# A change to a kernel

A Trainium2 kernel in Tile. Each change is traced through the code before it is run; then its result is given, and at the end why.

## The inputs

From the reference program:

~~~python
D_MODEL = 1024
BATCH = 1
SEQ = 256
DEPTH = 2
HEAD_DIM = 64
ATTN_HEADS = 8
ATTN_WIDTH = ATTN_HEADS * HEAD_DIM
GLA_HEADS = 4
GLA_DK = 64
GLA_DV = 128
GLA_K_WIDTH = GLA_HEADS * GLA_DK
GLA_V_WIDTH = GLA_HEADS * GLA_DV
GLA_GATE_RANK = 16
GLA_TAU = 16.0
GLA_CHUNK = 64
MIX_WIDTH = ATTN_WIDTH + GLA_V_WIDTH
IN_WIDTH = 3 * ATTN_WIDTH + 2 * GLA_K_WIDTH + 2 * GLA_V_WIDTH + GLA_GATE_RANK
D_FF = -(-8 * D_MODEL // (3 * 256)) * 256
ROPE_THETA = 500000.0
ROPE_DIM = HEAD_DIM // 4
DILATED_PATTERNS = ((128, 1), (512, 4), (2048, 16))
N_PATTERNS = len(DILATED_PATTERNS)
N_KEYS = DILATED_PATTERNS[0][0] // DILATED_PATTERNS[0][1] + 1
Q_BLOCK = 128
RMS_EPS = 1e-6
kernel_name = "hymba_dilated_gla_hybrid"
F32 = jnp.float32
_drawn_inputs = setup_inputs
def setup_inputs(seed: int = 0) -> dict:
    key = jax.random.key(seed)
    ks = jax.random.split(key, 16)
    L, D = DEPTH, D_MODEL
    def nrm(k, shape, fan_in):
        return jax.random.normal(k, shape, F32) * (fan_in ** -0.5)
    def gain(k, shape):
        return 1.0 + 0.05 * jax.random.normal(k, shape, F32)
    return {
        "x": jax.random.normal(ks[0], (BATCH, SEQ, D), F32),
        "mix_pre_norm": gain(ks[1], (L, D)),
        "mix_post_norm": gain(ks[2], (L, D)),
        "ffn_pre_norm": gain(ks[3], (L, D)),
        "ffn_post_norm": gain(ks[4], (L, D)),
        "w_in": nrm(ks[5], (L, D, IN_WIDTH), D),
        "gla_w_gate_up": nrm(ks[6], (L, GLA_GATE_RANK, GLA_K_WIDTH), GLA_GATE_RANK),
        "gla_b_gate": 0.1 * jax.random.normal(ks[7], (L, GLA_K_WIDTH), F32),
        "gla_out_norm": gain(ks[8], (L, GLA_V_WIDTH)),
        "attn_out_norm": gain(ks[9], (L, ATTN_WIDTH)),
        "w_out": nrm(ks[10], (L, MIX_WIDTH, D), MIX_WIDTH),
        "w_gate": nrm(ks[11], (L, D, D_FF), D),
        "w_up": nrm(ks[12], (L, D, D_FF), D),
        "w_down": nrm(ks[13], (L, D_FF, D), D_FF),
    }
def setup_inputs(seed=0):
    import zlib
    import numpy as np
    out = dict(_drawn_inputs(seed))
    spreads = {}
    factors = {}
    for name, (base, spread) in spreads.items():
        noise = np.random.default_rng([zlib.crc32(name.encode()), seed]).standard_normal(out[name].shape)
        drawn = base * np.exp(spread * noise) if base else spread * noise
        out[name] = __import__('jax').numpy.asarray(drawn.astype(out[name].dtype))
    for name, factor in factors.items():
        out[name] = (out[name] * factor).astype(out[name].dtype)
    return out
~~~

## The kernel

This version passes the check below. Parts that the changes do not touch are left out, as marked.

~~~python
import heapq
from contextlib import ExitStack
import numpy as np
import concourse.bacc as bacc
import concourse.bass as bass
import concourse.tile as tile
from concourse import mybir
from concourse._compat import with_exitstack
from concourse.bass_utils import run_bass_kernel_spmd
from concourse.masks import make_identity
F32 = mybir.dt.float32
R32 = mybir.dt.float32r
I32 = mybir.dt.int32
BF16 = mybir.dt.bfloat16
AF = mybir.ActivationFunctionType
ALU = mybir.AluOpType
PSUM = bass.MemoryType.PSUM
P = 128
S = 256
D = 1024
L = 2
H = 8
HD = 64
AW = 512
GH = 4
GDK = 64
GDV = 128
RANK = 16
CH = 64
IN_W = 3088
DFF = 2816
ROPE = 16
TAU = 16.0
EPS = 1e-6
NEG = -1e30
LEVELS = (16, 8, 4, 2, 1)
FF_CHUNKS = (512, 512, 512, 512, 384, 384)
NW = 9
NRAW = 4
NWARM = 4
UNITS0 = [(n, j) for n in ("aq", "ak", "gr", "gv", "av") for j in range(2)]
UNITS1 = [("gqk", 0), ("aq", 0), ("gqk", 1), ("aq", 1)] + UNITS0[2:]
BANKS = {"mm": 2, "tp": 2, "ac": 4}
SEM = 0.2
class Engine:
    def __init__(self, clock, name, eng):
        self.clock, self.name, self.eng = clock, name, eng
    def __getattr__(self, op):
        f = getattr(self.eng, op)
        def call(*args, **kw):
            aps = [a for a in args if isinstance(a, bass.AP)]
            ins = aps[1:] + [kw[k] for k in ("bias", "scale") if isinstance(kw.get(k), bass.AP)]
            outs = aps[:1]
            if isinstance(kw.get("accum_out"), bass.AP):
                outs.append(kw["accum_out"])
            elif op == "tensor_tensor_reduce":
                outs.append(ins.pop())
            if op == "matmul" and not kw.get("start"):
                ins.append(aps[0])
            self.clock.note(self.name, self.cost(op, aps, kw), ins, outs)
            return f(*args, **kw)
        return call
    def cost(self, op, aps, kw):
        n = 1
        for d in aps[0].shape[1:] if aps else ():
            n *= d
        if op in ("matmul", "transpose"):
# ... lines 68 to 70 left out
            if aps[1].dtype == R32:
                return max(n / 2400.0 + 0.003, cols / 1200.0)
            return 0.034 if n <= 32 else 2 * max(n / 1200.0, 0.4 * cols / 1200.0)
        if op == "dma_start":
            return n * 4 * aps[0].shape[0] / 360e3
# ... lines 76 to 83 left out
        if self.name == "Pool":
            return 0.55 if op == "tensor_tensor" else 0.1 + n / 960.0
        extra = 0.062 if op == "scalar_tensor_tensor" and len(aps) > 3 else 0.0
        return 0.068 + n / 960.0 + extra
class Clock:
    def __init__(self, nc):
        self.at = dict.fromkeys(("PE", "Act", "DVE", "Pool", "DMA"), 0.0)
        self.idle = 0.0
        self.queue = 0.5
# ... lines 93 to 96 left out
        self.slots = {}
# ... lines 98 to 100 left out
        self.count = 0
        self.pe = Engine(self, "PE", nc.tensor)
        self.act = Engine(self, "Act", nc.scalar)
        self.dve = Engine(self, "DVE", nc.vector)
        self.pool = Engine(self, "Pool", nc.gpsimd)
        self.dma = Engine(self, "DMA", nc.sync)
    @staticmethod
    def span(ap):
        pitch = ap.ap[0][0] or 1
        lo = ap.offset % pitch if pitch > 1 else ap.offset
        hi = lo + 1 + sum(abs(st) * (n - 1) for st, n in ap.ap[1:])
        return ap.tensor.name, lo, hi
    def ready(self, *aps):
        t = 0.0
        for ap in aps:
            name, lo, hi = self.span(ap)
            for l, h, e in self.writes.get(name, ()):
                if l < hi and lo < h:
                    t = max(t, e)
        return t
    def note(self, eng, cost, ins, outs):
        start = self.at[eng] if eng != "DMA" else 0.0
        for ap in outs:
            start = max(start, self.free.get(ap.tensor.name, 0.0))
        for ap in ins:
            r = self.ready(ap)
            start = max(start, r if eng == "PE" and ap in outs else r + SEM)
        if eng == "DMA":
            self.queue = max(self.queue, start, self.now()) + 0.47
# ... lines 130 to 137 left out
        self.at[eng] = end
        for b in banks:
            self.port[b] = (eng, end)
        for ap in ins + outs:
            self.last[ap.tensor.name] = end
        for ap in outs:
            name, lo, hi = self.span(ap)
            w = self.writes.setdefault(name, [])
            w[:] = [x for x in w if not (lo <= x[0] and x[1] <= hi)]
            w.append((lo, hi, end + (1.0 if eng == "DMA" else 0.0)))
    def tile(self, pool, shape, dtype, tag, bufs, name):
        slots = self.slots.setdefault(tag, [])
        free = 0.0
        while len(slots) >= bufs:
            done = [t for t in slots if t not in self.open]
            if done:
                t = min(done, key=lambda t: self.last.get(t, 0.0))
                slots.remove(t)
                free = self.last.get(t, 0.0) + SEM
                yield free
            else:
                yield self.now() + 0.1
        t = pool.tile(shape, dtype, tag=tag, bufs=bufs, name=name)
        slots.append(t.tensor.name)
        self.free[t.tensor.name] = free
        self.open.add(t.tensor.name)
        return t
    def close(self, *tiles):
        for t in tiles:
            self.open.discard(t.tensor.name)
    def after(self, new, old):
        self.free[new.tensor.name] = self.last.get(old.tensor.name, 0.0) + SEM
    def now(self):
        return max(self.at["PE"], self.idle)
    def spawn(self, gen, wake=0.0):
        self.count += 1
        heapq.heappush(self.tasks, (wake, self.count, gen))
    def settle(self):
        while True:
            for p in self.pumps:
                p()
            if not self.tasks or self.tasks[0][0] > self.now():
                return
            _, _, gen = heapq.heappop(self.tasks)
            wake = next(gen, None)
            if wake is not None:
                self.spawn(gen, wake)
    def run(self, main):
        for wake in main:
            while True:
                self.settle()
                if wake <= self.now():
                    break
                self.idle = min([wake, self.now() + 0.2] + [t[0] for t in self.tasks[:1]])
                self.idle = max(self.idle, self.now())
        while self.tasks:
            self.idle = max(self.now(), self.tasks[0][0])
            self.settle()
@with_exitstack
def trunk(ctx: ExitStack, tc: tile.TileContext, io: dict):
    nc = tc.nc
    const = ctx.enter_context(tc.tile_pool(name="const", bufs=1))
    wpool = ctx.enter_context(tc.tile_pool(name="wpool", bufs=NW))
    sb = ctx.enter_context(tc.tile_pool(name="sb", bufs=2))
    ps = ctx.enter_context(tc.tile_pool(name="ps", bufs=2, space=PSUM))
    ctx.enter_context(tc.manual_schedule())
    ck = Clock(nc)
    pe, act, dve, pool, dma, close = ck.pe, ck.act, ck.dve, ck.pool, ck.dma, ck.close
    def at(*aps):
        return ck.ready(*aps) + SEM
    def soon(*aps):
        return ck.ready(*aps) - 0.3
    def bank(tag, name):
        t = yield from ck.tile(ps, [P, 512], F32, tag, BANKS[tag], name)
        ck.port[t.tensor.name] = ("", 0.0)
        return t
    def t2(name):
        return ck.tile(sb, [P, 512], F32, "t2", 5, name)
    def wide(name):
        return ck.tile(sb, [P, D], F32, "wide", 2, name)
    def small(name, n=1):
        return sb.tile([P, n], F32, tag="small", bufs=20, name=name)
    queue = []
    def add(key, srcs, rows, n, g=None):
        step = max(1, 1056 // n)
        for k0 in range(0, rows, step):
            queue.append((key, k0, min(step, rows - k0), n, srcs, g))
    for l in range(L):
        w_in, w_out = io["w_in"][l], io["w_out"][l]
        add((l, "gqk"), [w_in[:, 1536:2048], w_in[:, 3072:3088]], 8, 528, 2 * l)
        for name, c0 in (("aq", 0), ("ak", 512), ("gr", 2560), ("gv", 2048), ("av", 1024)):
            add((l, name), [w_in[:, c0:c0 + 512]], 8, 512, 2 * l)
        add((l, "wo_g"), [w_out[512:1024, :]], 4, 1024)
        add((l, "wo_a"), [w_out[0:512, :]], 4, 1024)
        f0 = 0
        for c, fw in enumerate(FF_CHUNKS):
            add((l, "gate", c), [io["w_gate"][l][:, f0:f0 + fw]], 8, fw, 2 * l + 1)
            add((l, "up", c), [io["w_up"][l][:, f0:f0 + fw]], 8, fw, 2 * l + 1)
            if c:
                add((l, "down", c - 1), [io["w_down"][l][f0 - FF_CHUNKS[c - 1]:f0, :]],
                    FF_CHUNKS[c - 1] // P, 1024)
            f0 += fw
        last = len(FF_CHUNKS) - 1
        add((l, "down", last), [io["w_down"][l][f0 - FF_CHUNKS[last]:f0, :]],
            FF_CHUNKS[last] // P, 1024)
    where = {}
    for i, q in enumerate(queue):
        where.setdefault(q[0], []).append(i)
    raws, parts = [], []
    uses = [0] * len(queue)
    freed = [False] * len(queue)
    lows = [0]
    def load_next():
        key, k0, kk, n, srcs, g = queue[len(raws)]
        raw = wpool.tile([P, kk, n], F32, tag="raw", bufs=NRAW, name="raw")
        if len(raws) >= NRAW:
            ck.after(raw, raws[-NRAW])
        step = 1 if not raws else kk
        for k in range(0, kk, step):
            c0 = 0
            for src in srcs:
                w = src.shape[1]
                r0 = (k0 + k) * P
                dma.dma_start(raw[:, k:k + step, c0:c0 + w],
                              src[r0:r0 + step * P, :].rearrange("(k p) n -> p k n", p=P))
                c0 += w
        raws.append(raw)
    def split_next():
        key, k0, kk, n, srcs, g = queue[len(parts)]
        raw = raws[len(parts)]
        hi = wpool.tile([P, kk, n], R32, tag="wh", name="wh")
        lo = wpool.tile([P, kk, n], R32, tag="wl", name="wl")
        if len(parts) >= NW:
            for new, old in zip((hi, lo), parts[-NW]):
                ck.after(new, old)
        parts.append((hi, lo))
        ranges = [slice(0, kk)] if g is None else [slice(k, k + 1) for k in range(kk)]
        def run():
            for i, r in enumerate(ranges):
                gk = None if g is None else gcol[:, g * 8 + k0 + i:g * 8 + k0 + i + 1]
                yield ck.ready(raw[:, r, :]) - 0.1
                act.activation(hi[:, r, :], raw[:, r, :], AF.Copy, scale=1.0 if g is None else gk)
                yield soon(hi[:, r, :])
                if g is None:
                    dve.tensor_tensor(lo, raw, hi.bitcast(F32), op=ALU.subtract)
                else:
                    dve.scalar_tensor_tensor(lo[:, r, :], raw[:, r, :], gk,
                                             hi[:, r, :].bitcast(F32),
                                             op0=ALU.mult, op1=ALU.subtract)
            lows[0] += 1
        ck.spawn(run(), ck.now())
    def pump():
        while len(raws) < len(queue) and len(raws) < lows[0] + NRAW:
            load_next()
        i = len(parts)
        if (i < len(raws) and (i < NW or freed[i - NW]) and ck.ready(raws[i]) <= ck.now() + 0.2
                and ck.at["Act"] <= ck.now() + 0.5):
            split_next()
    def project(key, xt, outs, first=True, last=True, col_outer=False, only=None):
        idx = where[key]
        steps = []
        for i in idx:
            _, k0, kk, n, _, _ = queue[i]
            for k in range(kk):
                for o in range(len(outs)):
                    steps.append((o if col_outer else 0, i, k0, k, o))
        if col_outer:
            steps.sort()
        nk = sum(queue[i][2] for i in idx)
        cols, c = [], 0
        for o in outs:
            cols.append(slice(c, c + o.shape[-1]))
            c += o.shape[-1]
        if only is not None:
            steps = [t for t in steps if t[1] == idx[only]]
        left = {i: queue[i][2] * len(outs) for i in idx}
        for _, i, k0, k, o in steps:
            while lows[0] <= i:
                yield ck.now() + 0.2
            hi, lo = parts[i]
            xh, xl = xt[k0 + k]
            w_h, w_l = hi[:, k, cols[o]], lo[:, k, cols[o]]
            yield at(w_h, w_l, xh, xl)
            f = first and k0 + k == 0
            e = last and k0 + k == nk - 1
            pe.matmul(outs[o], xh, w_h, start=f, stop=False)
            pe.matmul(outs[o], xh, w_l, start=False, stop=False)
            pe.matmul(outs[o], xl, w_h, start=False, stop=e)
            left[i] -= 1
            if left[i] == 0:
                uses[i] += 1
                freed[i] = uses[i] == 2
    def gain(src, n, tag, bufs):
        t = sb.tile([P, n], F32, tag=tag, bufs=bufs, name=tag)
        dma.dma_start(t, bass.AP(tensor=src.tensor, offset=src.offset, ap=[[0, P], [1, n]]))
        return t
    gains = []
    for l in range(L):
        gains += [io["mix_post_norm"][l], io["ffn_post_norm"][l]]
    gtiles = {}
    def load_gain(i):
        if i < len(gains):
            gtiles[i] = gain(gains[i], D, "gain", 1)
    def rstd_of(parts_, n):
        v = small("var", n)
        if len(parts_) == 1:
            dve.tensor_scalar(v, parts_[0], EPS, None, op0=ALU.add)
        else:
            dve.scalar_tensor_tensor(v, parts_[0], EPS, parts_[1], op0=ALU.add, op1=ALU.add)
        r = small("rstd", n)
        pool.tensor_tensor(r, v, nhalf[:, :n], op=ALU.pow)
        return r
    def transpose_pe(src, t0, m, tp):
        for i in range(m):
            pe.transpose(tp[:, i * P:(i + 1) * P], src[:, (t0 + i) * P:(t0 + i + 1) * P], ident)
        return tp.rearrange("p (k t) -> p k t", t=P)[:, :m, :]
    def transpose_split(src, t0, m, j, name):
        hi = yield from ck.tile(sb, [P, 4, P], R32, f"xt{j}", 6, f"xh_{name}")
        lo = yield from ck.tile(sb, [P, 4, P], R32, f"xt{j}", 6, f"xl_{name}")
        tp = yield from bank("tp", f"tp_{name}")
        yield at(src[:, t0 * P:(t0 + m) * P])
        tv = transpose_pe(src, t0, m, tp)
        yield soon(tp)
        act.activation(hi[:, :m, :], tv, AF.Copy)
        dve.tensor_tensor(lo[:, :m, :], tv, hi[:, :m, :].bitcast(F32), op=ALU.subtract)
        close(tp)
        return [(hi[:, i, :], lo[:, i, :]) for i in range(m)]
    def close_x(xt):
        for hi, lo in xt:
            close(hi, lo)
    def pre_norm(j, out):
        xt = []
        for i in range(2):
            part = yield from transpose_split(h[j], 4 * i, 4, j, "x")
            xt += part
        out[j] = xt
        junk = yield from ck.tile(sb, [P, D], BF16, "t2", 5, "sq")
        yield soon(h[j])
        ms = small("ms")
        act.activation(junk, h[j], AF.Square, scale=1.0 / 32.0, accum_out=ms)
        close(junk)
        yield soon(ms)
        out[2][j] = rstd_of([ms], 1)
    def post_norm(j, banks, gi, then):
        g = gtiles[gi]
        ms, ts = [], []
        for i in range(2):
            t = yield from t2("pn")
            junk = yield from t2("sq")
            yield soon(banks[i])
            m = small("msh")
            act.activation(junk, banks[i], AF.Square, scale=1.0 / 32.0, accum_out=m)
            dve.tensor_tensor(t, banks[i], g[:, i * 512:(i + 1) * 512], op=ALU.mult)
            close(junk, banks[i])
            ms.append(m)
            ts.append(t)
        yield soon(*ms)
        r = rstd_of(ms, 1)
        yield soon(r)
        for i in range(2):
            c = slice(i * 512, (i + 1) * 512)
            dve.scalar_tensor_tensor(h[j][:, c], ts[i], r, h[j][:, c], op0=ALU.mult, op1=ALU.add)
            close(ts[i])
            if then is None:
                dma.dma_start(io["out"][0, j * P:(j + 1) * P, c], h[j][:, c])
        if j == 1:
            load_gain(gi + 1)
        if then is not None:
            yield from then
    def mixer(l, xin, xout):
        gi = 2 * l
        st = [dict() for _ in range(2)]
        mixed = [[None] * 8 for _ in range(2)]
        gup = sb.tile([RANK + 1, 256], F32, tag="gup", bufs=1, name="gup")
        g_attn = g_gla = None
        def row_gains():
            nonlocal g_gla
            dma.dma_start(gup[0:RANK, :], io["gla_w_gate_up"][l])
            dma.dma_start(gup[RANK:RANK + 1, :], io["gla_b_gate"][l:l + 1, :])
            g_gla = gain(io["gla_out_norm"][l], AW, "ghead", 1)
        def attn_gain():
            nonlocal g_attn
            g_attn = gain(io["attn_out_norm"][l], AW, "ghead", 1)
        def copy_out(src, j, t):
            while j not in xin[2]:
                yield ck.now() + 0.1
            yield soon(src, xin[2][j])
            act.activation(t, src, AF.Copy, scale=xin[2][j])
        def rows(hd):
            return slice((hd % 2) * GDK, (hd % 2 + 1) * GDK)
        def col(hd, t0):
            return (hd // 2) * P + t0
        def gla(j, qk):
            s = st[j]
            qks = yield from ck.tile(sb, [P, 529], F32, "qks", 1, "qks")
            pool.memset(qks[:, 528:529], 1.0)
            for i in range(2):
                yield from copy_out(qk[i][:, :264], j, qks[:, i * 264:(i + 1) * 264])
                close(qk[i])
            ltp = yield from bank("tp", "ltp")
            tp = yield from bank("tp", "tp_gqk")
            kq = yield from ck.tile(sb, [P, 512], F32, "kq", 2, "kq")
            yield at(qks)
            pe.transpose(ltp[0:RANK + 1, 0:P], qks[:, 512:529], ident)
            for i, c in enumerate((2, 3, 0, 1)):
                pe.transpose(tp[:, i * P:(i + 1) * P], qks[:, c * P:(c + 1) * P], ident)
            close(qks)
            lowt = sb.tile([RANK + 1, P], F32, tag="lowt", bufs=2, name="lowt")
            dve.tensor_copy(lowt, ltp[0:RANK + 1, 0:P])
            dve.tensor_copy(kq[:, 0:256], tp[:, 0:256])
            act.activation(kq[:, 256:512], tp[:, 256:512], AF.Copy, scale=GDK ** -0.5)
            close(ltp, tp)
            zb = yield from bank("tp", "z")
            yield at(lowt)
            for p in range(2):
                pe.matmul(zb[:, p * P:(p + 1) * P], gup[:, p * P:(p + 1) * P], lowt,
                          start=True, stop=True)
            z = zb[:, 0:256]
            e = sb.tile([P, 256], F32, tag="lsig", bufs=1, name="lsig")
# ... lines 457 to 463 left out
            b = yield from ck.tile(sb, [P, 256], F32, "decay", 1, "decay")
            dve.tensor_tensor_scan(b, scanm, e, 0.0, op0=ALU.mult, op1=ALU.add)
            b3 = b.rearrange("p (a t) -> p a t", t=P)
            exs = [None, None]
# ... lines 468 to 470 left out
            def ex(i):
                return exs[i // 4][:, i % 4, :]
            order = (32,) + LEVELS
            for i, ll in enumerate(order):
# ... lines 475 to 480 left out
                dve.tensor_tensor(ev[:, :, 1, :], bv[:, :, 1, :], ref, op=ALU.subtract)
                yield ck.at["DVE"] - 0.3
            yield soon(exs[0])
            act.activation(exs[0], exs[0], AF.Exp, scale=1.0 / TAU)
# ... lines 485 to 491 left out
            if j == 0:
                dve.tensor_tensor(xa[:, :, 0:CH], e64[:, :, 0:CH],
                                  bl1.to_broadcast([P, 2, CH]), op=ALU.add)
                dve.tensor_tensor(xa[:, :, CH:P], bl1.to_broadcast([P, 2, CH]),
                                  b3[:, :, CH:P], op=ALU.subtract)
            else:
                dve.tensor_copy(xa[:, :, 0:CH], b3[:, :, 0:CH])
                dve.tensor_tensor(xa[:, :, CH:P], b3[:, :, CH:P],
                                  bl0.to_broadcast([P, 2, CH]), op=ALU.add)
            close(b)
            yield soon(exs[1])
# ... lines 503 to 511 left out
            cross = sb.tile([P, 256], F32, tag=f"cross{j}", bufs=1, name=f"cross{j}")
# ... lines 513 to 556 left out
            dg = sb.tile([P, 2, 2, 32], F32, tag="dg", bufs=1, name="dg")
            pool.memset(dg, 0.0)
            if j == 1:
                s["pab"] = sb.tile([P, GH, P], F32, tag="pab", bufs=1, name="pab")
# ... lines 561 to 586 left out
        def gla_out(j, gv):
            s = st[j]
            t = sb.tile([P, 512], F32, tag="gv", bufs=2, name="gv")
# ... lines 590 to 612 left out
            dve.tensor_tensor(on, ob, s["gate"], op=ALU.mult)
# ... lines 614 to 622 left out
        def gate_of(j, gr):
            x = yield from t2("grs")
            e = sb.tile([P, 512], F32, tag="gate", bufs=2, name="gate")
# ... lines 626 to 641 left out
        kt = sb.tile([P, 4, 2 * P], F32, tag="kt", bufs=1, name="kt")
        def roped_t(j, src, dst):
# ... lines 644 to 650 left out
            a = sb.tile([P, H, ROPE], F32, tag="ra", bufs=1, name="ra")
            c = sb.tile([P, H, ROPE], F32, tag="rc", bufs=1, name="rc")
# ... lines 653 to 664 left out
        def attn_q(j, src):
            qt = sb.tile([P, 4, P], F32, tag="qt", bufs=2, name="qt")
            yield from roped_t(j, src, qt)
            st[j]["qt"] = qt
        def attn_k(j, src):
# ... lines 670 to 682 left out
            def one_group(gi, heads):
                sc = yield from bank("ac", "score")
                yield at(s["qt"], kt)
                for i, hd in enumerate(heads):
                    r = slice((hd % 2) * HD, (hd % 2 + 1) * HD)
                    pe.matmul(sc[:, i * nk:(i + 1) * nk], s["qt"][r, hd // 2, :],
                              kt[r, hd // 2, 0:nk], start=True, stop=True)
                pr = yield from ck.tile(sb, [P, 512], F32, "prob", 2, "prob")
                yield soon(sc)
                for i, hd in enumerate(heads):
                    c = slice(i * nk, (i + 1) * nk)
                    one = slice(hd, hd + 1)
                    dve.tensor_tensor_reduce(pr[:, c], sc[:, c], lc, -HD ** -0.5, -4.0 * NEG,
                                             ALU.add, ALU.min, nm[:, one])
                close(sc)
                for i, hd in enumerate(heads):
# ... lines 699 to 701 left out
                    act.activation(pr[:, c], pr[:, c], AF.Exp, bias=nm[:, one], scale=-1.0,
                                   accum_out=rs[:, one])
                tp = yield from bank("tp", "tp_prob")
                yield at(pr)
                for i in range(4):
                    pe.transpose(tp[:, i * P:(i + 1) * P], pr[:, i * P:(i + 1) * P], ident)
                close(pr)
                pt = yield from ck.tile(sb, [P, 512], F32, "ptile", 6, "ptile")
                yield soon(tp)
                if gi % 2:
                    dve.tensor_copy(pt, tp)
                else:
                    act.activation(pt, tp, AF.Copy)
                close(tp)
                for i, hd in enumerate(heads):
                    s["pts"][hd] = (pt, i * (j + 1))
            for gi, heads in enumerate(groups):
                ck.spawn(one_group(gi, heads), ck.now())
        def attn_v(j, src):
            s = st[j]
            t = sb.tile([P, 512], F32, tag="av", bufs=2, name="av")
            yield from copy_out(src, j, t)
            close(src)
            s["av"] = t
            ob = yield from bank("ac", "att_o")
            nb = j + 1
            for hd in range(H):
                while hd not in s["pts"]:
                    yield ck.now() + 0.1
                pt, i = s["pts"][hd]
                yield at(pt, t)
                c = slice(hd * HD, (hd + 1) * HD)
                for m in range(nb):
                    pe.matmul(ob[:, c], pt[:, (i + m) * P:(i + m + 1) * P],
                              st[m]["av"][:, c], start=(m == 0), stop=(m == nb - 1))
            close(*[pt for pt, _ in s["pts"].values()])
            ri = small("rinv", H)
# ... lines 739 to 753 left out
            yield soon(r)
            dve.tensor_scalar(on, on, r, None, op0=ALU.mult)
            mixed[j][0:4] = yield from transpose_split(on, 0, 4, j, "a")
            close(on)
        task = {"gqk": gla, "aq": attn_q, "ak": attn_k, "gr": gate_of, "gv": gla_out, "av": attn_v}
        def go(gen):
            ck.spawn(gen, ck.now())
        def pair_bank():
            a = yield from bank("mm", "gqk0")
            b = yield from bank("ac", "gqk1")
            return [a, b]
        def first_pair():
            outs = {}
            for part in range(4):
                for j in range(2):
                    while xin[j] is None:
                        yield ck.now() + 0.2
                    if j not in outs:
                        outs[j] = yield from pair_bank()
                    yield from project((l, "gqk"), xin[j], [o[:, :264] for o in outs[j]],
                                       only=part)
            for j in range(2):
                go(gla(j, outs[j]))
        def unit(name, j):
            while xin[j] is None:
                yield ck.now() + 0.2
            if name == "gqk":
                outs = yield from pair_bank()
                yield from project((l, name), xin[j], [o[:, :264] for o in outs])
                go(gla(j, outs))
            else:
                pb = yield from bank("mm", name)
                yield from project((l, name), xin[j], [pb])
                if name == "av":
                    close_x(xin[j])
                go(task[name](j, pb))
        if l:
            act.preload_act_table_set("natural_log_exp_and_others")
        row_gains()
        if l == 0:
            yield from first_pair()
        for name, j in UNITS1 if l else UNITS0:
            yield from unit(name, j)
        for j in range(2):
            bk = []
            for i in range(2):
                o = yield from bank("ac", f"wo{i}")
                bk.append(o)
            for part, lo in (("wo_g", 4), ("wo_a", 0)):
                while mixed[j][lo] is None:
                    yield ck.now() + 0.2
                yield from project((l, part), mixed[j][lo:lo + 4], bk, first=(lo == 4),
                                   last=(lo == 0))
                close_x(mixed[j][lo:lo + 4])
            go(post_norm(j, bk, gi, pre_norm(j, xout)))
    def ffn(l, xin, xout):
        gi = 2 * l + 1
        nch = len(FF_CHUNKS)
        acc = [None, None]
        hid = {}
        sgs = {}
        loaded = []
        def gate(c, j):
            while xin[j] is None:
                yield ck.now() + 0.2
            fw = FF_CHUNKS[c]
            gb = yield from bank("mm", "gate_ps")
            yield from project((l, "gate", c), xin[j], [gb[:, :fw]])
            ck.spawn(silu(c, j, gb), ck.now())
        def silu(c, j, gb):
            fw = FF_CHUNKS[c]
            sg = yield from t2("sg")
            while j not in xin[2]:
                yield ck.now() + 0.1
            yield soon(gb, xin[2][j])
            if not loaded:
                act.preload_act_table(AF.Silu)
                loaded.append(1)
            act.activation(sg[:, :fw], gb[:, :fw], AF.Silu, scale=xin[2][j])
            close(gb)
            sgs[c, j] = sg
        def up(c, j):
            fw = FF_CHUNKS[c]
            ub = yield from bank("mm", "up_ps")
            yield from project((l, "up", c), xin[j], [ub[:, :fw]])
            if c == nch - 1:
                close_x(xin[j])
            ck.spawn(hidden(c, j, ub), ck.now())
        def hidden(c, j, ub):
            m = FF_CHUNKS[c] // P
            while (c, j) not in sgs:
                yield ck.now() + 0.1
            sg = sgs[c, j]
            yield soon(ub, sg)
            dve.scalar_tensor_tensor(sg[:, :m * P], ub[:, :m * P], xin[2][j], sg[:, :m * P],
                                     op0=ALU.mult, op1=ALU.mult)
            close(ub)
            hid[c, j] = yield from transpose_split(sg, 0, m, j, "h")
            close(sg)
        def down(c, j):
            if acc[j] is None:
                acc[j] = []
                for i in range(2):
                    o = yield from bank("ac", f"dn{j}{i}")
                    acc[j].append(o)
            while (c, j) not in hid:
                yield ck.now() + 0.2
            yield from project((l, "down", c), hid[c, j], acc[j], first=(c == 0),
                               last=(c == nch - 1), col_outer=(c == nch - 1))
            close_x(hid[c, j])
        for c in range(nch):
            if c == 0:
                seq = [(gate, 0), (up, 0), (gate, 1), (up, 1)]
            else:
                seq = [(gate, 0), (gate, 1), (up, 0), (up, 1)]
            for part, j in seq:
                yield from part(c, j)
            if 0 < c < nch - 1:
                for j in range(2):
                    yield from down(c - 1, j)
        for j in range(2):
            yield from down(nch - 2, j)
            yield from down(nch - 1, j)
            then = pre_norm(j, xout) if l + 1 < L else None
            ck.spawn(post_norm(j, acc[j], gi, then), ck.now())
    act.preload_act_table_set("natural_log_exp_and_others")
    warm = sb.tile([P, P], F32, tag="kt", bufs=1, name="warm")
    dve.memset(warm, 0.0)
    nhalf = const.tile([P, 4], F32, name="nhalf")
    ident = const.tile([P, P], F32, name="ident")
    make_identity(nc, ident)
    pool.memset(nhalf, -0.5)
    gla_pt = []
    for j in range(2):
        t = const.tile([P, GH, P], F32, name=f"gla_pt{j}")
        pool.memset(t, 0.0)
        gla_pt.append(t)
    logc = const.tile([P, 3, P], F32, name="logc")
    rope = const.tile([P, 2, 2, ROPE], F32, name="rope")
    scanm = const.tile([P, 2 * P], F32, name="scanm")
    gmask = const.tile([P, len(LEVELS) + 1, 32], I32, name="gmask")
    h = [const.tile([P, D], F32, name=f"h{j}") for j in range(2)]
    grow = sb.tile([32, P], F32, tag="kq", bufs=2, name="grow")
    gcol = const.tile([P, 32], F32, name="gcol")
    for n in range(4):
        src = io[("mix_pre_norm", "ffn_pre_norm")[n % 2]][n // 2]
        dma.dma_start(grow[8 * n:8 * n + 8, :], src.rearrange("(k p) -> k p", p=P))
    for i in range(2):
        c = slice(i * 512, (i + 1) * 512)
        dma.dma_start(h[0][:, c], io["x"][0, 0:P, c])
        if i == 0:
            load_next()
    dma.dma_start(h[1], io["x"][0, P:2 * P, :])
    for _ in range(3):
        load_next()
    def start():
        wps = yield from bank("ac", "warm")
        for _ in range(NWARM):
            pe.matmul(wps[:, :P], warm, warm, start=True, stop=True)
        tp = yield from bank("tp", "tp_gain")
        yield at(grow)
        pe.transpose(tp[:, 0:32], grow, ident[0:32, 0:32])
        act.activation(gcol, tp[:, 0:32], AF.Copy)
        close(tp)
        ck.pumps.append(pump)
        for j in range(2):
            ck.spawn(pre_norm(j, xt), ck.now())
        yield at(h[0][:, 0:512]) + 1.0
        for _ in range(NWARM):
            pe.matmul(wps[:, :P], warm, warm, start=True, stop=True)
        close(wps)
        yield 20.0
        for t, name in ((rope, "rope"), (scanm, "scanm"), (logc, "logc"), (gmask, "gmask")):
            dma.dma_start(t, io[name])
        yield 60.0
        load_gain(0)
    xt = [None, None, {}]
    ck.spawn(start())
    def main():
        x = xt
        for l in range(L):
            xf = [None, None, {}]
            yield from mixer(l, x, xf)
            x = [None, None, {}]
            yield from ffn(l, xf, x)
    ck.run(main())
def tables():
    t = np.arange(S)
    dist = t[:, None] - t[None, :]
    mult = ((dist >= 0) & (dist <= 128)).astype(np.float64)
    mult += (dist >= 0) & (dist % 4 == 0) & (dist <= 512)
    mult += (dist >= 0) & (dist % 16 == 0) & (dist <= 2048)
    lc = np.where(mult > 0, 8.0 * np.log(np.maximum(mult, 1.0)), NEG).astype(np.float32)
    logc = np.stack([lc[:P, :P], lc[P:, :P], lc[P:, P:]], axis=1)
    half = ROPE // 2
    inv = np.float32(500000.0) ** (-(np.arange(half, dtype=np.float32) * np.float32(2.0))
                                   / np.float32(ROPE))
    ang = t.astype(np.float32)[:, None] * inv.astype(np.float32)[None, :]
    cos, sin = np.cos(ang), np.sin(ang)
    rope = np.stack([np.concatenate([cos, cos], 1), np.concatenate([-sin, sin], 1)], axis=1)
    rope = rope.reshape(2, P, 2, ROPE).transpose(1, 0, 2, 3).astype(np.float32)
    scanm = np.ones((P, 2 * P), np.float32)
    scanm[:, ::CH] = 0.0
    s = np.arange(32)[:, None]
    u = np.arange(32)[None, :]
    ms = [(s // (2 * ll) == u // (2 * ll)) & (s % (2 * ll) < ll) & (u % (2 * ll) >= ll)
          for ll in LEVELS] + [s == u]
    gmask = np.tile(np.stack(ms, axis=1), (4, 1, 1)).astype(np.int32)
    return {"logc": logc, "rope": rope, "scanm": scanm, "gmask": gmask}
def kernel(**inputs):
    arrays = {k: np.ascontiguousarray(np.asarray(v)) for k, v in inputs.items()}
    arrays.update({k: np.ascontiguousarray(v) for k, v in tables().items()})
    nc = bacc.Bacc("TRN2", target_bir_lowering=False, num_devices=1)
    io = {}
    for k, v in arrays.items():
        io[k] = nc.dram_tensor(k, v.shape, mybir.dt.from_np(v.dtype), kind="ExternalInput").ap()
    io["out"] = nc.dram_tensor("out_0_dram", arrays["x"].shape, F32, kind="ExternalOutput").ap()
    with tile.TileContext(nc) as tc:
        trunk(tc, io)
    if not nc.is_finalized():
        nc.finalize()
    r = run_bass_kernel_spmd(nc, [arrays], core_ids=[0])
    return r.results[0]["out_0_dram"]
~~~

## The check

Each version is built for the chip and then run in the instruction-level simulator with its race detector on. The run must end, and the outputs must be finite and agree with the reference within bounds. A version can fail by a data race, a semaphore race, a deadlock, NaN or inf, wrong values, a read of memory that it has not written, or a refusal by the build. The simulator fills memory that was never written with NaN and refuses most reads of bytes that still belong to an earlier tile. Tile gives a tile its slot at its first write; tiles of one tag take their slots in the order in which the code first writes them, while other ready work may be reordered; a deadlock over slots is found when the kernel is built.

## Change 1, to the kernel above

~~~diff
--- before.py
+++ after.py
@@ -37,8 +37,9 @@
 FF_CHUNKS = (512, 512, 512, 512, 384, 384)
 NW = 9
 NRAW = 4
-NWARM = 4
-UNITS0 = [(n, j) for n in ("aq", "ak", "gr", "gv", "av") for j in range(2)]
+NWARM = (6, 2)
+NSTEP = 3
+UNITS0 = [(n, j) for n in ("gqk", "ak", "gr", "gv", "av") for j in range(2)]
 UNITS1 = [("gqk", 0), ("aq", 0), ("gqk", 1), ("aq", 1)] + UNITS0[2:]
 BANKS = {"mm": 2, "tp": 2, "ac": 4}
 SEM = 0.2
@@ -224,15 +225,18 @@
             queue.append((key, k0, min(step, rows - k0), n, srcs, g))
     for l in range(L):
         w_in, w_out = io["w_in"][l], io["w_out"][l]
-        add((l, "gqk"), [w_in[:, 1536:2048], w_in[:, 3072:3088]], 8, 528, 2 * l)
-        for name, c0 in (("aq", 0), ("ak", 512), ("gr", 2560), ("gv", 2048), ("av", 1024)):
-            add((l, name), [w_in[:, c0:c0 + 512]], 8, 512, 2 * l)
+        for name in ("gqk", "aq", "ak", "gr", "gv", "av") if l else ("aq", "gqk", "ak", "gr", "gv", "av"):
+            if name == "gqk":
+                add((l, name), [w_in[:, 1536:2048], w_in[:, 3072:3088]], 8, 528, l)
+            else:
+                c0 = {"aq": 0, "ak": 512, "gr": 2560, "gv": 2048, "av": 1024}[name]
+                add((l, name), [w_in[:, c0:c0 + 512]], 8, 512, l)
         add((l, "wo_g"), [w_out[512:1024, :]], 4, 1024)
         add((l, "wo_a"), [w_out[0:512, :]], 4, 1024)
         f0 = 0
         for c, fw in enumerate(FF_CHUNKS):
-            add((l, "gate", c), [io["w_gate"][l][:, f0:f0 + fw]], 8, fw, 2 * l + 1)
-            add((l, "up", c), [io["w_up"][l][:, f0:f0 + fw]], 8, fw, 2 * l + 1)
+            add((l, "gate", c), [io["w_gate"][l][:, f0:f0 + fw]], 8, fw, L + l)
+            add((l, "up", c), [io["w_up"][l][:, f0:f0 + fw]], 8, fw, L + l)
             if c:
                 add((l, "down", c - 1), [io["w_down"][l][f0 - FF_CHUNKS[c - 1]:f0, :]],
                     FF_CHUNKS[c - 1] // P, 1024)
@@ -252,7 +256,7 @@
         raw = wpool.tile([P, kk, n], F32, tag="raw", bufs=NRAW, name="raw")
         if len(raws) >= NRAW:
             ck.after(raw, raws[-NRAW])
-        step = 1 if not raws else kk
+        step = 1 if len(raws) < NSTEP else kk
         for k in range(0, kk, step):
             c0 = 0
             for src in srcs:
@@ -315,6 +319,8 @@
             while lows[0] <= i:
                 yield ck.now() + 0.2
             hi, lo = parts[i]
+            while xt[k0 + k] is None:
+                yield ck.now() + 0.1
             xh, xl = xt[k0 + k]
             w_h, w_l = hi[:, k, cols[o]], lo[:, k, cols[o]]
             yield at(w_h, w_l, xh, xl)
@@ -354,8 +360,8 @@
     def transpose_split(src, t0, m, j, name):
         hi = yield from ck.tile(sb, [P, 4, P], R32, f"xt{j}", 6, f"xh_{name}")
         lo = yield from ck.tile(sb, [P, 4, P], R32, f"xt{j}", 6, f"xl_{name}")
+        yield at(src[:, t0 * P:(t0 + m) * P])
         tp = yield from bank("tp", f"tp_{name}")
-        yield at(src[:, t0 * P:(t0 + m) * P])
         tv = transpose_pe(src, t0, m, tp)
         yield soon(tp)
         act.activation(hi[:, :m, :], tv, AF.Copy)
@@ -371,6 +377,15 @@
             part = yield from transpose_split(h[j], 4 * i, 4, j, "x")
             xt += part
         out[j] = xt
+        yield from row_factor(j, out)
+    def first_x(j, out):
+        out[j] = [None] * 8
+        for i in range(2):
+            part = yield from transpose_split(h[j], 4 * i, 4, j, "x")
+            out[j][4 * i:4 * i + 4] = part
+        yield 11.0
+        yield from row_factor(j, out)
+    def row_factor(j, out):
         junk = yield from ck.tile(sb, [P, D], BF16, "t2", 5, "sq")
         yield soon(h[j])
         ms = small("ms")
@@ -410,8 +425,9 @@
         mixed = [[None] * 8 for _ in range(2)]
         gup = sb.tile([RANK + 1, 256], F32, tag="gup", bufs=1, name="gup")
         g_attn = g_gla = None
-        def row_gains():
+        def row_gains(wake):
             nonlocal g_gla
+            yield wake
             dma.dma_start(gup[0:RANK, :], io["gla_w_gate_up"][l])
             dma.dma_start(gup[RANK:RANK + 1, :], io["gla_b_gate"][l:l + 1, :])
             g_gla = gain(io["gla_out_norm"][l], AW, "ghead", 1)
@@ -769,11 +785,10 @@
                     while xin[j] is None:
                         yield ck.now() + 0.2
                     if j not in outs:
-                        outs[j] = yield from pair_bank()
-                    yield from project((l, "gqk"), xin[j], [o[:, :264] for o in outs[j]],
-                                       only=part)
+                        outs[j] = yield from bank("mm", "aq")
+                    yield from project((l, "aq"), xin[j], [outs[j]], only=part)
             for j in range(2):
-                go(gla(j, outs[j]))
+                go(attn_q(j, outs[j]))
         def unit(name, j):
             while xin[j] is None:
                 yield ck.now() + 0.2
@@ -789,12 +804,18 @@
                 go(task[name](j, pb))
         if l:
             act.preload_act_table_set("natural_log_exp_and_others")
-        row_gains()
         if l == 0:
+            go(row_gains(9.0))
             yield from first_pair()
+        else:
+            go(row_gains(0.0))
         for name, j in UNITS1 if l else UNITS0:
             yield from unit(name, j)
+        while "p" not in st[1]:
+            yield ck.now() + 0.2
         for j in range(2):
+            while mixed[j][4] is None:
+                yield ck.now() + 0.2
             bk = []
             for i in range(2):
                 o = yield from bank("ac", f"wo{i}")
@@ -893,38 +914,48 @@
     scanm = const.tile([P, 2 * P], F32, name="scanm")
     gmask = const.tile([P, len(LEVELS) + 1, 32], I32, name="gmask")
     h = [const.tile([P, D], F32, name=f"h{j}") for j in range(2)]
-    grow = sb.tile([32, P], F32, tag="kq", bufs=2, name="grow")
-    gcol = const.tile([P, 32], F32, name="gcol")
-    for n in range(4):
-        src = io[("mix_pre_norm", "ffn_pre_norm")[n % 2]][n // 2]
-        dma.dma_start(grow[8 * n:8 * n + 8, :], src.rearrange("(k p) -> k p", p=P))
-    for i in range(2):
+    gcol = const.tile([P, 4 * 8], F32, name="gcol")
+    def grow_of(name, t):
+        dma.dma_start(t, io[name].rearrange("l (k p) -> (l k) p", p=P))
+        return t
+    def load_x(j, i):
         c = slice(i * 512, (i + 1) * 512)
-        dma.dma_start(h[0][:, c], io["x"][0, 0:P, c])
-        if i == 0:
-            load_next()
-    dma.dma_start(h[1], io["x"][0, P:2 * P, :])
-    for _ in range(3):
+        dma.dma_start(h[j][:, c], io["x"][0, j * P:(j + 1) * P, c])
+    load_x(0, 0)
+    grow = grow_of("mix_pre_norm", sb.tile([16, P], F32, tag="kq", bufs=2, name="grow"))
+    load_next()
+    load_x(1, 0)
+    load_next()
+    load_x(0, 1)
+    load_x(1, 1)
+    for _ in range(2):
         load_next()
+    def gain_t(grow, c0):
+        tp = yield from bank("tp", "tp_gain")
+        yield at(grow)
+        pe.transpose(tp[:, 0:16], grow, ident[0:16, 0:16])
+        act.activation(gcol[:, c0:c0 + 16], tp[:, 0:16], AF.Copy)
+        close(tp)
     def start():
         wps = yield from bank("ac", "warm")
-        for _ in range(NWARM):
+        for _ in range(NWARM[0]):
             pe.matmul(wps[:, :P], warm, warm, start=True, stop=True)
-        tp = yield from bank("tp", "tp_gain")
-        yield at(grow)
-        pe.transpose(tp[:, 0:32], grow, ident[0:32, 0:32])
-        act.activation(gcol, tp[:, 0:32], AF.Copy)
-        close(tp)
+        yield from gain_t(grow, 0)
         ck.pumps.append(pump)
         for j in range(2):
-            ck.spawn(pre_norm(j, xt), ck.now())
-        yield at(h[0][:, 0:512]) + 1.0
-        for _ in range(NWARM):
+            ck.spawn(first_x(j, xt), ck.now())
+        yield at(h[0][:, 0:512]) + 0.1
+        for _ in range(NWARM[1]):
             pe.matmul(wps[:, :P], warm, warm, start=True, stop=True)
         close(wps)
-        yield 20.0
-        for t, name in ((rope, "rope"), (scanm, "scanm"), (logc, "logc"), (gmask, "gmask")):
+        for t, name, wake in ((rope, "rope", 8.0), (scanm, "scanm", 14.0), (logc, "logc", 16.0),
+                              (gmask, "gmask", 18.0)):
+            yield wake
             dma.dma_start(t, io[name])
+        t = sb.tile([P, D], F32, tag="gain", bufs=1, name="fgrow")
+        fgrow = grow_of("ffn_pre_norm", t[0:16, 0:P])
+        yield 40.0
+        yield from gain_t(fgrow, 16)
         yield 60.0
         load_gain(0)
     xt = [None, None, {}]
~~~

### Trace

1. The diff, in order.
   - `NWARM` becomes a tuple and `NSTEP = 3` is new. `UNITS0` starts with `gqk` in place of `aq`.
   - Layer 0 queues `aq` before `gqk`. Gain indices become `l` and `L + l`.
   - The first three raw loads are cut into single k rows.
   - `project` waits for `xt[k0 + k]`. `transpose_split` takes its `tp` bank after its wait.
   - `first_x` and `row_factor` are split out of `pre_norm`.
   - `row_gains` becomes a task that writes `gup` and `g_gla`.
   - `first_pair` projects `aq` into two `mm` banks and spawns `attn_q` twice.
   - Two waits precede `wo`, on `st[1]["p"]` and `mixed[j][4]`.
   - The gains load as two [16, 128] blocks, into a tile of tag `kq` and the corner of a tile of tag `gain`. `gain_t` fills `gcol` in halves. The table DMAs are staggered.

2. Gain columns. The new view `"l (k p) -> (l k) p"` puts layer l, block k in row 8l + k. `gain_t(grow, 0)` therefore gives mix l, k in column 8l + k, and `gain_t(fgrow, 16)` gives ffn l, k in column 16 + 8l + k. The reader uses `g * 8 + k0 + i`. For mix layer 1, block 7, g = 1 gives column 15. For ffn layer 0, g = 2 gives 16, and for ffn layer 1, block 7, g = 3 gives 31. All agree. The merge of l and k is legal, since l steps 1024 = 8 × 128.

3. Operands of `gain_t`. The transpose takes [16, 128] with `ident[0:16, 0:16]` into `tp[:, 0:16]`, all starting at partition 0. ScalarE then copies PSUM to SBUF, an access the Trainium skill's PSUM page allows. Only the 16 × 128 corner of `fgrow`'s tile is written, and only that corner is read, so no unwritten byte enters.

4. Could the ffn half of `gcol` be read before it is written? Layer 0 has six mixer weights of four queue entries each (1056 // 512 = 2 rows, 1056 // 528 = 2 rows), 24 in all. `wo_g` and `wo_a` add four each, so the first gate entry is 32. `split_next` needs `freed[23]`, the last `av` part used by both j. That follows twelve projections of about 24 matmuls at roughly 0.216 us, or 48 narrower ones, which is above 60 us of PE time on the clock. `gain_t(fgrow, 16)` wakes at 40 and needs one `tp` bank, polled every 0.1. The write is emitted first with a wide margin. The mix half is emitted before `ck.pumps.append(pump)`, hence before any split.

5. Tag `gain` with `bufs=1`: `fgrow`'s DMA comes first, its only reader is the transpose after 40, and `load_gain(0)` follows in the same generator after 60. The slot's release precedes the next first write in code order. `post_norm` reads `gtiles[0]` only after the layer's projections and `wo`, past 70 on the clock, so the key exists. For `kq`, `grow` is transposed before any `gla` runs.

6. `first_pair`. `aq` has four parts. For part 0, `f` is true at k = 0 alone; for part 3, `e` is true at k = 7. The j = 0 and j = 1 accumulations sit in separate `mm` banks, so neither start clears the other. `uses[i]` reaches 2 after both j. Queue order `aq, gqk, ak, …` equals consumption order. `UNITS1` still uses `UNITS0[2:]`, which has the same eight entries as before.

7. `first_x` sets `out[j] = [None] * 8`, then fills it by slice in the same list. `xin[j]` is that list, so the new loop in `project` sees the fill. Could a None reach `close_x`? It runs after the `av` projection has passed all eight entries. `copy_out` waits for `j not in xin[2]`, and `row_factor` supplies it after 11.0.

8. Banks and slots. With both `mm` banks held by `aq`, `unit("gqk", 0)` polls until `attn_q` has consumed one; `attn_q` needs no second `mm` in the printed lines. The x transposes keep four of six `xt{j}` slots, as before. `gla` takes two `tp` banks, but `qks` has one slot and is closed only after both are taken, so two `gla` tasks cannot each hold one. The moved `yield` in `transpose_split` shortens a hold.

9. Reads of `rope`, `scanm`, `logc` and `gmask` against emission at 8, 14, 16 and 18. Four x halves (0.73 us each) and four `aq` entries (1.46 us each) give about 8.7 us after the 0.5 start, plus 1.0 latency, so `attn_q` starts past 10. `gqk` ends past 16, with the scan later still. Scores follow `ak`, past 21. The level masks follow a dozen DVE operations after the scan. The heap pops smaller wakes first, so every table DMA is emitted before its reader.

10. `gup` and `g_gla`. Layer 0 emits them at 9, against a `gla` past 16. In layer 1 the task re-enters with wake 0.0 and is popped at once, long before the first `gqk` projection ends. `gla` and `gate_of` read the closure after the assignment.

11. Does `"p"` ever enter `st[1]`? The printed lines show `pab`, `gate`, `qt`, `av` and `pts`; lines 561 to 586 of `gla` and part of `gla_out` are left out. The writer is not visible. Were it missing, `main` would poll for ever while the kernel is built. Nothing printed contradicts the key.

12. Two `attn_q` tasks now start together. `ra` and `rc` have `bufs=1` and come from plain `sb.tile`. If the body yielded between writing `a` and its last read, the second `a` could be written in code order before the first's reader, and the slots would cycle. Lines 653 to 664 are left out, so this stays a risk without a shown fault.

13. `warm` shares tag `kt` with `bufs=1`. Both warm bursts are emitted by about 4 us, before the first `kt` write in `attn_k`. The split raw loads cover the same bytes in k rows.

14. Weighing. No printed line yields a wrong value, an unwritten read or a bank conflict. The residual risks, both deadlock or hang, are the unseen `"p"` key and the simultaneous rope tiles. The riskiest new access is the ffn split's read of `gcol[:, 16:32]`, closed by `yield 40.0` before `gain_t(fgrow, 16)` against `freed[i - NW]`. The forecast is a pass.

Verdict before the run: it passes the check (chance of passing: 76 in 100).

### Result

The version passed the check.

## Why change 1 passed

A near version deadlocked:

~~~text
DeadlockException: Deadlock detected!
Tile kq_510 (needed by I-538, InstTensorCopy from kernel.py::62) is waiting for a slot of tag 'kq' (without tag= or offset=, a tile's tag is its name) of pool 'sb' (bufs=2); all of that tag's slots are held by grow_283, kq_406.
Tile raw_566 (needed by I-567, InstDMACopy from kernel.py::62) is waiting for a slot of tag 'raw' (without tag= or offset=, a tile's tag is its name) of pool 'wpool' (bufs=4); all of that tag's slots are held by raw_413, raw_458, raw_502, raw_518.
Tile tp_gain_612 (needed by I-613, InstMatmult from kernel.py::62) is waiting for a slot of tag 'tp' of pool 'ps' (bufs=2); all of that tag's slots are held by tp_gqk_509, z_551.
[cut]
~~~

From that version to this one:

~~~diff
--- before.py
+++ after.py
@@ -916,6 +916,5 @@
     h = [const.tile([P, D], F32, name=f"h{j}") for j in range(2)]
     gcol = const.tile([P, 4 * 8], F32, name="gcol")
-    def grow_of(name):
-        t = sb.tile([2 * 8, P], F32, tag="kq", bufs=2, name="grow")
+    def grow_of(name, t):
         dma.dma_start(t, io[name].rearrange("l (k p) -> (l k) p", p=P))
         return t
@@ -924,5 +923,5 @@
         dma.dma_start(h[j][:, c], io["x"][0, j * P:(j + 1) * P, c])
     load_x(0, 0)
-    grow = grow_of("mix_pre_norm")
+    grow = grow_of("mix_pre_norm", sb.tile([16, P], F32, tag="kq", bufs=2, name="grow"))
     load_next()
     load_x(1, 0)
@@ -954,5 +953,6 @@
             yield wake
             dma.dma_start(t, io[name])
-        fgrow = grow_of("ffn_pre_norm")
+        t = sb.tile([P, D], F32, tag="gain", bufs=1, name="fgrow")
+        fgrow = grow_of("ffn_pre_norm", t[0:16, 0:P])
         yield 40.0
         yield from gain_t(fgrow, 16)
~~~

The easiest place to break is the slot held by `fgrow`. Its reader, the transpose in `gain_t(fgrow, 16)`, is emitted only after `yield 40.0`, so whichever tag carries it loses a slot until then.

In the near version it took a second `kq` tile by plain `sb.tile`. `ck.slots` does not count such a tile, so `gla` was let through. The message shows the cycle: `kq_510`, needed by I-538, waits while `grow_283` (likely the ffn one, since both were named `grow`) and `kq_406` hold `kq`. Freeing `grow_283` needs the gain transpose, I-613, whose `tp_gain_612` waits behind `tp_gqk_509` and `z_551`. `tp_gqk_509` is likely what I-538 copies out, so it cannot free first. The `raw_566` line is likely a consequence.

Here `fgrow` sits in `tag="gain"`, `bufs=1`. The next tile of that tag comes from `load_gain(0)`, which the same generator emits after the transpose and after `yield 60.0`. No printed `gla` tile uses that tag. The first `grow` stays in `kq`, but `yield from gain_t(grow, 0)` emits its transpose before the pump starts, hence before any `gla`.

The rule, that a tile waits until a slot of its tag is released and that such a cycle stops the build, comes from the message and the check's text.

The trace in hindsight. The forecast was right. Step 5 decided it: `fgrow`'s only reader precedes `load_gain(0)` in one generator, and `grow` is transposed before any `gla`. Recounted: 24 mixer entries, first gate entry 32, `freed[23]`, about 62.8 us of projections. Step 14 ranked the `gcol` read as riskiest; the near run points to the slot of step 5 instead. The pass settles the open doubts of steps 11 and 12: the `"p"` wait ends and the two `attn_q` tasks build. Step 9's times, and the order of readers in steps 10 and 13, lean on `note`, partly left out. Nothing about the chip is settled.

To carry over. When a tile with a late reader is moved into a shared tag, check whether the next tile of that tag is first written after that reader in code order, and whether the reader's own bank can be held by work waiting for that slot. Count tiles made outside the kernel's own slot tracking.
